# A change to a kernel

A Trainium2 kernel in Tile. Each change is traced through the code before it is run; then its result is given, and at the end why.

## The inputs

From the reference program:

~~~python
D_MODEL = 1024
BATCH = 1
SEQ = 256
DEPTH = 2
D_FF = 2816
EPS = 1e-6
FOURIER_GROUPS = 8
FOURIER_GROUP_DIM = 128
FOURIER_WIDTH = FOURIER_GROUPS * FOURIER_GROUP_DIM
DIL_PAIRS = ((128, 1), (512, 4), (2048, 16))
DIL_HEADS_PER_GROUP = 2
DIL_HEAD_DIM = 64
DIL_HEADS = DIL_HEADS_PER_GROUP * len(DIL_PAIRS)
DIL_WIDTH = DIL_HEADS * DIL_HEAD_DIM
DIL_OUT_WIDTH = DIL_HEADS_PER_GROUP * DIL_HEAD_DIM
DIFF_HEADS = 4
DIFF_HEAD_DIM = 64
DIFF_QK_WIDTH = DIFF_HEADS * 2 * DIFF_HEAD_DIM
DIFF_V_DIM = 2 * DIFF_HEAD_DIM
DIFF_V_WIDTH = DIFF_HEADS * DIFF_V_DIM
SUBLN_EPS = 1e-5
Q_BLOCK = 128
IN_WIDTH = FOURIER_WIDTH + 3 * DIL_WIDTH + 2 * DIFF_QK_WIDTH + DIFF_V_WIDTH
N_BRANCHES = 3
NUM_BUCKETS = 32
MAX_DISTANCE = 1024
N_BIAS_HEADS = DIL_HEADS + DIFF_HEADS
NEG_INF = -1e30
DEPTH_2 = 1
MOBA_HEADS = 8
MOBA_HEAD_DIM = 128
MOBA_WIDTH = MOBA_HEADS * MOBA_HEAD_DIM
MOBA_BLOCK = 256
MOBA_TOPK = 3
MOBA_QCHUNK = 32
ROPE_DIM = MOBA_HEAD_DIM // 4
ROPE_THETA = 500000.0
def setup_inputs(seed=0):
    out = dict(first_inputs(seed))
    for name, value in second_inputs(seed + 1).items():
        if name != "x":
            out[name + "_2"] = value
    return out
def setup_inputs(seed=0):
    import zlib
    import numpy as np
    out = dict(_drawn_inputs(seed))
    spreads = {}
    factors = {}
    for name, (base, spread) in spreads.items():
        noise = np.random.default_rng([zlib.crc32(name.encode()), seed]).standard_normal(out[name].shape)
        drawn = base * np.exp(spread * noise) if base else spread * noise
        out[name] = jnp.asarray(drawn.astype(out[name].dtype))
    for name, factor in factors.items():
        out[name] = (out[name] * factor).astype(out[name].dtype)
    return out
~~~

## The kernel

This version passes the check below. Parts that the changes do not touch are left out, as marked.

~~~python
import math
import numpy as np
import concourse.bacc as bacc
import concourse.bass as bass
import concourse.tile as tile
from concourse import mybir
# ... lines 7 to 12 stand in the diff
AX = mybir.AxisListType
PSUM = bass.MemoryType.PSUM
S, D, L = 256, 1024, 2
# ... lines 16 to 24 stand in the diff
    return [(w, k, c0, c1) for k in range(lo, hi)]
# ... lines 26 to 37 left out
    tiles = [(d, k, 512 * n, 512 * n + 512) for n in range(2) for k in range(22)]
# ... lines 39 to 114 left out
        mid = t // (2 * h) * 2 * h + h
# ... lines 116 to 131 left out
    for ch in dense_chunks():
# ... lines 133 to 165 left out
def build(tc, I, out, tap=None, stop=None, start=None):
    nc = tc.nc
    I = {k[2:]: v for k, v in I.items()}
    V, A, T, G, SP = nc.vector, nc.scalar, nc.tensor, nc.gpsimd, nc.sync
    if tap is None:
        tap = lambda *a: None
    class Stop(Exception):
        pass
    def at(name):
        if stop == name:
            raise Stop
# ... lines 177 to 185 left out
    def enter(name, bufs, **kw):
        p = pool(name, bufs, **kw)
        opened[name] = p
        return p.__enter__()
    def leave(*names):
        for n in names:
            opened.pop(n).__exit__(None, None, None)
    con = enter("con", 1)
    def const(name, src, shape, dt=FT):
# ... lines 195 to 201 left out
    gains = const("gains", I["gains"], [128, 6, 8])
# ... lines 203 to 207 left out
    tables = tc.dram_tile([128, 5120], FT, name="tables")
# ... lines 209 to 244 stand in the diff
            for f in now:
# ... lines 246 to 264 stand in the diff
            V.tensor_tensor(lo, src, hi, OP.subtract)
        else:
            A.activation(hi, src, AF.Copy, scale=scale)
            V.scalar_tensor_tensor(lo, src, scale, hi, op0=OP.mult, op1=OP.subtract)
    def prod(ps, xh, xl, wh, wl, start, stop_):
# ... lines 270 to 285 stand in the diff
        G.tensor_tensor(o, o, mhalf[:, :n], op=OP.pow)
    try:
        dense = []
        off = 0
        for ch in dense_chunks():
            w = width(ch)
            dense.append((bass.AP(tensor=I["dense"].tensor, offset=I["dense"].offset + off, ap=[[w, 128], [1, w]]), w))
            off += 128 * w
        for q in range(4 * NE + 5):
            if q < 4 * NE:
                dense += [(I["exp_in"][q // 4, q % 4, h], 2048) for h in range(2)]
            if q >= 5:
# ... lines 298 to 306 stand in the diff
        adp = enter("ada", 2)
        ad1 = enter("ada1", 1)
        psA = enter("psA", 6, space=PSUM)
        psT = enter("psT", 2, space=PSUM)
        def bank(name="mm"):
            return psA.tile([128, 512], FT, name=name, tag="mm")
        def tbank(name="tp"):
# ... lines 314 to 324 stand in the diff
            dm = ad1.tile([10, 512], FT, name="tb_dm", tag="row")
            G.dma_start(dm, I["dil_mask"])
            c = ad1.tile([128, 8], FT, name="ada_c")
# ... lines 328 to 337 left out
            yield
            tiles = {}
            def load(i):
# ... lines 341 to 351 stand in the diff
                        V.tensor_scalar(acc, w, c[:, 0:1], None, op0=OP.mult)
                    else:
                        V.scalar_tensor_tensor(acc, w, c[:, k:k + 1], acc, op0=OP.mult, op1=OP.add)
# ... lines 355 to 373 left out
        def turned(src, k, n=2):
# ... lines 375 to 380 left out
        def make_xt(X, src, half, gcol=None):
            for k in (4 * half, 4 * half + 2):
# ... lines 383 to 385 left out
                else:
                    for i in range(2):
                        split(X[0][:, k + i], X[1][:, k + i], p[:, 256 * i:256 * i + 256],
# ... lines 389 to 395 stand in the diff
            r = sm.tile([128, 2], FT, name=name)
            V.tensor_tensor(r, ss[:, 0:2], ss[:, 2:4], OP.add)
# ... lines 398 to 402 left out
        class Norm:
            def __init__(self, gcol):
                self.g = gcol
                self.X = new_xt()
                self.ss = sm.tile([128, 4], FT, name="ss")
            def half(self, h):
                make_xt(self.X, x, h, self.g)
                sumsq(self.ss, x, h)
                if h == 1:
                    self.r = rms_of(self.ss, 1e-6)
        def ffn(norm, next_gain):
            X = norm.X
            with pool("ffn", 1) as fp, pool("ffw", 2) as fw:
# ... lines 416 to 421 left out
                for j in range(6):
# ... lines 423 to 425 left out
                    def silu():
# ... lines 427 to 433 stand in the diff
                        pu = [bank("u") for _ in range(2)]
                        step(pu, 0, 4)
# ... lines 436 to 455 left out
                                               op0=OP.mult, op1=OP.mult)
# ... lines 457 to 492 stand in the diff
            mp = enter("mx", 1)
            qk = mp.tile([128, 14, S], FT, name="qk")
# ... lines 495 to 511 left out
            ds_ = (fo.tile([128, 2, 256], FR, name="dsh"), fo.tile([128, 2, 256], FR, name="dsl"))
            dc_ = (fo.tile([128, 256], FR, name="dch"), fo.tile([128, 256], FR, name="dcl"))
# ... lines 514 to 520 stand in the diff
            def row_rstd(dg):
                p = tbank()
                for t in range(2):
                    T.matmul(p[:, 128 * t:128 * t + 128], lhsT=ones, rhs=dg[:, t], start=True, stop=True)
                A.activation(rb, p[:, :S], AF.Copy)
# ... lines 526 to 532 stand in the diff
                        split(dc_[0], dc_[1], dcr)
                    if h == 1:
                        for t in range(2):
                            sl = slice(512 * n, 512 * n + 512)
# ... lines 537 to 549 left out
            def fourier_b(g2, r):
# ... lines 551 to 558 left out
                V.tensor_tensor(y[:, :, 1:128], pc[:, :, 1:128], sn, OP.subtract)
                V.tensor_tensor(y[:, :, 255:128:-1], pc[:, :, 1:128], sn, OP.add)
# ... lines 561 to 573 stand in the diff
                                           op0=OP.mult, op1=OP.mult)
                f = g // 2
                if f < 5:
# ... lines 577 to 579 left out
# ... lines 580 to 588 stand in the diff
            ycT = (vp.tile([128, 4, S], FR, name="ych"), vp.tile([128, 4, S], FR, name="ycl"))
# ... lines 590 to 596 stand in the diff
            V.tensor_tensor(lam[:, 2:3], lam[:, 1:2], lam[:, 0:1], OP.subtract)
            V.tensor_scalar(lam[:, 3:4], lam[:, 2:3], -lam_init, None, op0=OP.add)
            nlam = lam[:, 3:4]
            def dil_unit(s, qt):
# ... lines 601 to 603 left out
                lo = aw.tile([128, 3, 256], FT, name="dlog", tag="lo")
                p = [bank("dsc"), bank("dsc")]
                for i in range(3):
                    T.matmul(p[i // 2][:, 256 * (i % 2):256 * (i % 2) + 256], lhsT=qk[rows, i, q], rhs=qk[rows, 3 + i],
                             start=True, stop=True)
                V.tensor_tensor(lo[:, 0:2], p[0].rearrange("p (a b) -> p a b", a=2), bias[:, s:s + 3:2, c], OP.add)
# ... lines 610 to 615 stand in the diff
                pT = a1.tile([128, 6, 128], FT, name="dpT", tag="pT")
# ... lines 617 to 630 left out
            def diff_unit(h, qt):
# ... lines 632 to 634 left out
                for m in range(2):
                    rows = slice(64 * m, 64 * m + 64)
                    T.matmul(p[m][:, :256], lhsT=qk[rows, 6 + h, q], rhs=qk[rows, 10 + h], start=True, stop=True)
                lo = aw.tile([128, 2, 256], FT, name="flog", tag="lo")
                for m in range(2):
# ... lines 640 to 650 stand in the diff
                V.scalar_tensor_tensor(lo[:, 0], lo[:, 1], f[:, 6:7], lo[:, 0], op0=OP.mult, op1=OP.add)
                yield
                pt = tbank()
                for i in range(2):
                    T.transpose(pt[:, 128 * i:128 * i + 128], lo[:, 0, 128 * i:128 * i + 128], ident)
                aT = a1.tile([128, 2, 128], FT, name="faT", tag="pT")
                A.activation(aT.rearrange("p a b -> p (a b)"), pt[:, :256], AF.Copy)
                yield
                rc, ss, on = yct[qt]
                po = bank("fpv")
                for i in range(2):
# ... lines 662 to 668 stand in the diff
# ... lines 669 to 675 left out
                split(ycT[0][:, :, q], ycT[1][:, :, q], pt.rearrange("p (a b) -> p a b", a=4), sg)
# ... lines 677 to 710 stand in the diff
            tap(f"yb{l}", ybT)
            tap(f"yc{l}", ycT)
            M_t = mp.tile([128, 2, 8, S], FR, name="mrg", tag="bm")
            M = (M_t[:, 0], M_t[:, 1])
            m = mp.tile([128, 2, D], FT, name="m", tag="qk")
            def gated(ps, zz, n, first):
                for t in range(2):
# ... lines 718 to 720 left out
# ... lines 721 to 734 stand in the diff
                    gate(1, zs(0))
# ... lines 736 to 742 stand in the diff
            tap(f"m{l}", m)
            nxt = Norm(next_gain)
# ... lines 745 to 751 stand in the diff
                    if h == 1:
                        sl = slice(512 * n, 512 * n + 512)
# ... lines 754 to 757 left out
        def second_mixer():
# ... lines 759 to 821 left out
            def turn():
                if pend:
                    nat, dst, n = pend.pop(0)
                    for c in (0, 2):
                        p = turned(nat, c)
                        A.activation(two(dst, 4 * n + c), p, AF.Copy)
# ... lines 828 to 834 stand in the diff
# ... lines 835 to 842 left out
            for dst in (kT, mv):
# ... lines 844 to 850 stand in the diff
                        rotate(ps, kT, n)
                    else:
                        for t in range(2):
# ... lines 854 to 860 stand in the diff
                T.matmul(p[:, 0:128], lhsT=qT[:, h, 0:128], rhs=kT[:, h, 0:128], start=True, stop=True)
                T.matmul(p[:, 128:384], lhsT=qT[:, h, 128:256], rhs=kT[:, h], start=True, stop=True)
                e = mw.tile([128, 384], FT, name="me")
                V.tensor_tensor(e[:, 0:128], p[:, 0:128], causal, OP.add)
                V.tensor_copy(e[:, 128:256], p[:, 128:256])
                V.tensor_tensor(e[:, 256:384], p[:, 256:384], causal, OP.add)
                f = mw.tile([128, 8], FT, name="mf")
# ... lines 868 to 873 stand in the diff
                yield
                pt = tbank()
                for i in range(3):
                    T.transpose(pt[:, 128 * i:128 * i + 128], e[:, 128 * i:128 * i + 128], ident)
                pT = mw.tile([128, 3, 128], FT, name="mpT")
                A.activation(pT.rearrange("p a b -> p (a b)"), pt[:, :384], AF.Copy)
                yield
                po = bank("mpv")
                hs = slice(128 * h, 128 * h + 128)
                T.matmul(po[:, 0:128], lhsT=pT[:, 0], rhs=mv[:, 0, hs], start=True, stop=True)
                for i in range(2):
# ... lines 885 to 891 stand in the diff
# ... lines 892 to 895 left out
# ... lines 896 to 919 stand in the diff
# ... lines 920 to 928 left out
            leave("lsw")
# ... lines 930 to 941 stand in the diff
                make_xt(oaT, oa, h)
            leave("mobaw", "moban", "moba")
# ... lines 944 to 952 left out
            def gla_unit(h, t):
# ... lines 954 to 989 left out
                po = bank("go")
                T.matmul(po[:, :256], lhsT=Sc[:, 0], rhs=gv[:, t, vs], start=True, stop=t == 0)
# ... lines 992 to 1006 stand in the diff
                else:
                    bg = zb.tile([128, 512], FT, name="bg")
# ... lines 1009 to 1016 stand in the diff
# ... lines 1017 to 1038 left out
            for n in range(2):
# ... lines 1040 to 1046 stand in the diff
                            make_xt(M, m, 0)
                    gated(ps, 2 * b + n, n, b == 0)
            ps = [[bank("o") for _ in range(2)] for _ in range(2)]
# ... lines 1050 to 1056 stand in the diff
                        sl = slice(512 * n, 512 * n + 512)
# ... lines 1058 to 1064 left out
        def moe(r):
# ... lines 1066 to 1068 left out
            slots = ep.tile([128, SL], FT, name="slots")
            G.dma_start(slots, I["slots"])
            before = ep.tile([128, 128], FT, name="before")
# ... lines 1072 to 1079 left out
            wT = ep.tile([NE, 2, 128], FT, name="wgtT")
# ... lines 1081 to 1089 stand in the diff
            B2 = rp.tile([128, D], FT, name="B2")
# ... lines 1091 to 1169 left out
                def __init__(self, g):
                    self.g = g
                    self.oh = w2.tile([128, 2, 256], FR, name="oh")
                    self.x = xgp.tile([128, 8, 4, 2, SL], FR, name="xgt")
                    self.w = w2.tile([128, 4, 2, 128], FT, name="ohw")
                    self.todo = [lambda k=k: self.gather(k) for k in range(8)] + \
                                [lambda e=e: self.weights(e) for e in (0, 2)]
                    for t in range(2):
                        V.tensor_tensor(self.oh[:, t].rearrange("p (a b) -> p a b", a=4),
                                        rep(pos[:, t, 4 * g:4 * g + 4], SL, 2), rep(slots, 4, 1), OP.is_equal)
# ... lines 1180 to 1205 left out
                def step(self):
                    if self.todo:
                        self.todo.pop(0)()
# ... lines 1209 to 1220 left out
            def combine(e, n):
                g = grp[e // 4]
                for t in range(2):
                    T.matmul(y[t][n], lhsT=g.w[:, e % 4, t], rhs=osb[e, n], start=False, stop=e == NE - 1)
# ... lines 1225 to 1240 stand in the diff
                    pfs[0] = pfp.tile([128, 8, SL], FT, name="pf")
                pf = pfs[0]
                for c in range(4):
                    T.matmul(pf[:, 4 * (c // 2) + 2 * (j % 2) + c % 2], lhsT=hs[:, 128 * c:128 * c + 128], rhs=fold,
                             start=True, stop=True)
                if j % 2 == 0:
                    return
                hf = j // 2
                v = w2.tile([128, 8, SL], FT, name="v")
                V.tensor_tensor(v, pf, rep(ebias[:, e, 8 * hf:8 * hf + 8], SL, 2), OP.add)
                V.tensor_scalar(v, v, 7.0, None, op0=OP.min)
                V.tensor_scalar(v[:, 4:8], v[:, 4:8], -7.0, 1.0, op0=OP.max, op1=OP.add)
# ... lines 1253 to 1277 stand in the diff
                    count = nc.values_load(most[:, 0:1], min_val=0, max_val=S,
                                           skip_runtime_bounds_check_because="a count of at most S tokens")
# ... lines 1280 to 1299 left out
            ys = yp.tile([128, 2, D], FT, name="ys")
# ... lines 1301 to 1388 left out
        def finish(ys, fn):
            ss = sm.tile([128, 4], FT, name="ss")
            for t in range(2):
                V.tensor_tensor(x[:, t], x[:, t], ys[:, t], OP.add)
            for n in range(2):
                sumsq(ss, x, n)
            r = rms_of(ss, 1e-5)
            for t in range(2):
                V.scalar_tensor_tensor(ys[:, t], x[:, t], r[:, t:t + 1], fn, op0=OP.mult, op1=OP.mult)
# ... lines 1398 to 1446 stand in the diff
              finish(ys, fn)
          except Stop:
# ... lines 1449 to 1453 left out
def kernel(**inputs):
    arrays = layout({k: np.asarray(v) for k, v in inputs.items()})
    nc = bacc.Bacc("TRN2", target_bir_lowering=False, num_devices=1)
    I = {k: nc.dram_tensor(k, v.shape, mybir.dt.from_np(v.dtype), kind="ExternalInput").ap() for k, v in arrays.items()}
# ... lines 1458 to 1462 left out
~~~

## The check

Each version is built for the chip and then run in the instruction-level simulator with its race detector on. The run must end, and the outputs must be finite and agree with the reference within bounds. A version can fail by a data race, a semaphore race, a deadlock, NaN or inf, wrong values, a read of memory that it has not written, or a refusal by the build. The simulator fills memory that was never written with NaN and refuses most reads of bytes that still belong to an earlier tile. Tile gives a tile its slot at its first write; tiles of one tag take their slots in the order in which the code first writes them, while other ready work may be reordered; a deadlock over slots is found when the kernel is built.

## Change 1, to the kernel above

~~~diff
--- before.py
+++ after.py
@@ -7,6 +7,7 @@
 from concourse.bass_utils import run_bass_kernel_spmd
 FT = mybir.dt.float32
 FR = mybir.dt.float32r
+BF = mybir.dt.bfloat16
 I32 = mybir.dt.int32
 AF = mybir.ActivationFunctionType
 OP = mybir.AluOpType
@@ -16,9 +17,8 @@
 DFF = 2816
 NE, SL = 32, 64
 NEG = -1e30
-RAW = 2
-MORE = 2
-MOREHL = 1
+RAW, HL = 3, 5
+MORE, MOREHL = 2, 1
 SECOND = 0
 GLA_LEVELS = [1, 2, 4, 8, 16, 32, 64]
 def ks(w, lo, hi, c0, c1):
@@ -209,36 +209,32 @@
     poswgt = tc.dram_tile([2, 128, 2, NE], FT, name="poswgt")
     mods = tc.dram_tile([4, D], FT, name="mods")
     class Stream:
-        def __init__(self, chunks, raw, hl, names, ahead=2):
-            self.ch, self.raw, self.hl = chunks, raw, hl
-            self.nraw, self.ahead = names, ahead
-            self.d = self.c = self.u = 0
+        def __init__(self, chunks, raw, hl):
+            self.ch, self.raw, self.hl = chunks, [raw] * RAW, [hl] * HL
+            self.d = self.c = self.u = self.step = 0
             self.R, self.C = {}, {}
-            self.hook = None
-            self.more = self.morehl = None
-            self.pre, self.post, self.step = [], [], 0
-            self.skip = 0
+            self.pre, self.post = [], []
+            self.side = self.units = None
         def load(self):
             if self.d < len(self.ch):
                 ap, w = self.ch[self.d]
-                p = self.raw
-                if self.more:
-                    p = self.more[self.d % (len(self.more))]
-                r = p.tile([128, 2048], FT, name="raw")
+                r = self.raw[self.d % len(self.raw)].tile([128, 2048], FT, name="raw")
                 SP.dma_start(r[:, :w], ap)
                 self.R[self.d] = r
                 self.d += 1
         def convert(self):
-            i = self.c
-            r, w = self.R.pop(i), self.ch[i][1]
-            p = self.morehl[i % len(self.morehl)] if self.morehl else self.hl
-            h = p.tile([128, 2048], FR, name="wh")
-            lo = p.tile([128, 2048], FR, name="wl")
-            A.activation(h[:, :w], r[:, :w], AF.Copy)
-            V.tensor_tensor(lo[:, :w], r[:, :w], h[:, :w], OP.subtract)
-            self.C[i] = (h, lo)
+            i, h = divmod(self.c, 2)
+            r, w = self.R[i], self.ch[i][1] // 2
+            p = self.hl[self.c % len(self.hl)]
+            hi = p.tile([128, 1024], FR, name="wh")
+            lo = p.tile([128, 1024], FR, name="wl")
+            A.activation(hi[:, :w], r[:, h * w:h * w + w], AF.Copy)
+            V.tensor_tensor(lo[:, :w], r[:, h * w:h * w + w], hi[:, :w], OP.subtract)
+            self.C[self.c] = (hi, lo)
             self.c += 1
-            self.load()
+            if h:
+                del self.R[i]
+                self.load()
         def due(self, q):
             now = [f for n, f in q if n <= self.step]
             q[:] = [(n, f) for n, f in q if n > self.step]
@@ -246,19 +242,25 @@
                 f()
         def later(self, q, n, f):
             q.append((self.step + n, f))
+        def start(self, chunk=0):
+            self.d, self.c, self.u = chunk, 2 * chunk, 2 * chunk
+            for _ in range(RAW):
+                self.load()
         def get(self):
-            if self.u == self.skip:
-                while self.d < min(self.skip + self.nraw, len(self.ch)):
-                    self.load()
             self.step += 1
             self.due(self.pre)
-            while self.c <= min(self.u + self.ahead, len(self.ch) - 1):
+            while self.c < min(self.u + len(self.hl), 2 * len(self.ch)):
                 self.convert()
             self.due(self.post)
-            if self.hook:
-                self.hook()
+            if self.u % 2 == 0:
+                if self.units:
+                    self.units.step()
+            elif self.side:
+                next(self.side, None)
             self.u += 1
             return self.C.pop(self.u - 1)
+    def get():
+        return st.get()
     def split(hi, lo, src, scale=None):
         if scale is None:
             A.activation(hi, src, AF.Copy)
@@ -270,16 +272,22 @@
         T.matmul(ps, lhsT=xh, rhs=wh, start=start, stop=False)
         T.matmul(ps, lhsT=xh, rhs=wl, start=False, stop=False)
         T.matmul(ps, lhsT=xl, rhs=wh, start=False, stop=stop_)
-    def mm_tok(ps, X, W, pieces, w, last, mid=None):
-        xh, xl = X
-        wh, wl = W
-        for t in range(2):
-            if t == 1 and mid:
+    def mm_tok(ps, X, klist, w, last, mid=None):
+        n = len(klist) // 2
+        for h in range(2):
+            wh, wl = get()
+            for t in range(2):
+                sl = slice(128 * t, 128 * t + 128)
+                for i, k in enumerate(klist[h * n:h * n + n]):
+                    prod(ps[t][:, :w], X[0][:, k, sl], X[1][:, k, sl], wh[:, w * i:w * i + w], wl[:, w * i:w * i + w],
+                         k == 0, k == last)
+            if mid and h == 0:
                 mid()
-            for k, o in pieces:
-                sl = slice(128 * t, 128 * t + 128)
-                prod(ps[t][:, :w], xh[:, k, sl], xl[:, k, sl], wh[:, o:o + w], wl[:, o:o + w],
-                     k == 0, k == last)
+    def wide(p, X, lo=0, hi=8):
+        wh, wl = get()
+        for i, k in enumerate(range(lo, hi)):
+            w = slice(128 * i, 128 * i + 128)
+            prod(p, wh[:, w], wl[:, w], X[0][:, k], X[1][:, k], k == 0, k == 7)
     def rms_power(o, ss, scale, eps):
         V.tensor_scalar(o, ss, scale, eps, op0=OP.mult, op1=OP.add)
         n = o.shape[-1]
@@ -298,9 +306,8 @@
                 e, j = divmod(q - 5, 4)
                 dense.append((I["exp_out"][e, j // 2, j % 2], 2048))
         raw = enter("raw", RAW)
-        hl = enter("hl", 3)
-        st = Stream(dense, raw, hl, RAW)
-        get = st.get
+        hl = enter("hl", HL)
+        st = Stream(dense, raw, hl)
         sm = enter("small", 2)
         jk = enter("junk", 1)
         xtp = enter("xt", 1)
@@ -314,11 +321,11 @@
             return psT.tile([128, 512], FT, name=name, tag="tp")
         def two(tile_, k):
             return tile_[:, k:k + 2].rearrange("p a b -> p (a b)")
-        def chunk4(h, w=512):
-            return [(4 * h + i, w * i) for i in range(4)]
+        def chunk4(h):
+            return range(4 * h, 4 * h + 4)
         ada = {"cols": con.tile([128, 2, 8], FT, name="ada_cols")}
         def side_steps():
-            oh = ad1.tile([32, 512], FT, name="tb_oh")
+            oh = ad1.tile([32, 512], FT, name="tb_oh", tag="acc")
             G.dma_start(oh, I["onehot"])
             rb = ad1.tile([32, 10], FT, name="tb_rb")
             G.dma_start(rb, I["rel_bias"])
@@ -341,11 +348,11 @@
                 if i < 96:
                     s, k = divmod(i, 8)
                     tiles[i] = adp.tile([128, 512], FT, name="ada_w")
-                    SP.dma_start(tiles[i], I["ada"][s // 2, k][:, 512 * (s % 2):512 * (s % 2) + 512])
+                    G.dma_start(tiles[i], I["ada"][s // 2, k][:, 512 * (s % 2):512 * (s % 2) + 512])
             load(0)
             load(1)
             for s in range(12):
-                acc = ad1.tile([128, 512], FT, name="ada_acc")
+                acc = ad1.tile([128, 512], FT, name="ada_acc", tag="acc")
                 for k in range(8):
                     w = tiles.pop(8 * s + k)
                     if k == 0:
@@ -389,7 +396,7 @@
                               gcol[:, k + i:k + i + 1])
         def sumsq(ss, src, half):
             for t in range(2):
-                junk = jk.tile([128, 512], FT, name="junk")
+                junk = jk.tile([128, 512], BF, name="junk")
                 A.activation(junk, src[:, t, 512 * half:512 * half + 512], AF.Square,
                              accum_out=ss[:, 2 * half + t:2 * half + t + 1])
         def rms_of(ss, eps, name="rstd", pre=None):
@@ -427,7 +434,7 @@
                         for t in range(2):
                             A.activation(s[:, t, :w], pg[t][:, :w], AF.Silu, scale=norm.r[:, t:t + 1])
                     def step(ps, lo, n):
-                        mm_tok(ps, X, get(), [(lo + i, w * i) for i in range(n)], w, 7)
+                        mm_tok(ps, X, range(lo, lo + n), w, 7)
                     if j == 0:
                         step(pg, 0, 4)
                         norm.half(1)
@@ -457,36 +464,40 @@
                     pend = (j, w, h)
                 nxt = Norm(next_gain) if next_gain is not None else None
                 tiles = [(n, k) for n in range(2) for k in range(22)]
-                for c in range(11):
-                    W = get()
-                    part = tiles[4 * c:4 * c + 4]
-                    for n in range(2):
-                        pcs = [(k, 512 * i) for i, (m, k) in enumerate(part) if m == n]
-                        if not pcs:
-                            continue
-                        if pcs[0][0] == 0:
-                            ps = [bank("d") for _ in range(2)]
-                        mm_tok(ps, hT, W, pcs, 512, 21)
-                        if pcs[-1][0] == 21:
-                            sl = slice(512 * n, 512 * n + 512)
-                            for t in range(2):
-                                V.scalar_tensor_tensor(x[:, t, sl], ps[t], 0.5, x[:, t, sl],
-                                                       op0=OP.mult, op1=OP.add)
-                    if c == 0:
+                for c in range(22):
+                    n, k = tiles[2 * c]
+                    if k == 0:
+                        ps = [bank("d") for _ in range(2)]
+                    wh, wl = get()
+                    for t in range(2):
+                        sl = slice(128 * t, 128 * t + 128)
+                        for i in range(2):
+                            w = slice(512 * i, 512 * i + 512)
+                            prod(ps[t], hT[0][:, k + i, sl], hT[1][:, k + i, sl], wh[:, w], wl[:, w],
+                                 k + i == 0, k + i == 21)
+                    if k == 20:
+                        sl = slice(512 * n, 512 * n + 512)
+                        for t in range(2):
+                            V.scalar_tensor_tensor(x[:, t, sl], ps[t], 0.5, x[:, t, sl], op0=OP.mult, op1=OP.add)
+                    if c == 1:
                         turn(*pend)
-                    if c == 7 and nxt:
+                    if c == 14 and nxt:
                         nxt.half(0)
                 return nxt
         class Steps:
             def __init__(self, units):
-                self.units, self.live = list(units), []
+                self.todo, self.live = list(units), []
             def step(self):
-                if self.units:
-                    self.live.append(self.units.pop(0))
+                if self.todo:
+                    self.live.append(self.todo.pop(0))
                 for u in list(self.live):
                     if next(u, "end") == "end":
                         self.live.remove(u)
-                return bool(self.units or self.live)
+                return bool(self.todo or self.live)
+            def finish(self):
+                while self.step():
+                    pass
+                st.units = None
         def mixer(l, norm, next_gain):
             X = norm.X
             lam_init = 0.8 - 0.6 * math.exp(-0.3 * l)
@@ -514,7 +525,7 @@
             ain = (fo.tile([128, 2, D], FR, name="ah"), fo.tile([128, 2, D], FR, name="al"))
             def after_first():
                 norm.half(1)
-                dg = sm.tile([128, 2, 128], FT, name="diag")
+                dg = mp.tile([128, 2, 128], FT, name="diag")
                 for t in range(2):
                     V.tensor_scalar(dg[:, t], ident, norm.r[:, t:t + 1], None, op0=OP.mult)
                 return dg
@@ -526,7 +537,7 @@
             ps = [[bank("a") for _ in range(2)] for _ in range(2)]
             for h in range(2):
                 for n in range(2):
-                    mm_tok(ps[n], X, get(), chunk4(h), 512, 7)
+                    mm_tok(ps[n], X, chunk4(h), 512, 7)
                     if h == 0 and n == 0:
                         dg = after_first()
                         split(ds_[0], ds_[1], dsr)
@@ -561,13 +572,9 @@
                 split(yaT[0][:, 2 * g2:2 * g2 + 2], yaT[1][:, 2 * g2:2 * g2 + 2], y)
             r = None
             for g in range(0, 14, 2):
-                W = get()
                 p = bank("qk")
                 for i in range(2):
-                    for k in range(8):
-                        o = 1024 * i + 128 * k
-                        prod(p[:, 256 * i:256 * i + 256], W[0][:, o:o + 128], W[1][:, o:o + 128],
-                             X[0][:, k], X[1][:, k], k == 0, k == 7)
+                    wide(p[:, 256 * i:256 * i + 256], X)
                 for i in range(2):
                     isq = g + i < 3 or 6 <= g + i < 10
                     V.scalar_tensor_tensor(qk[:, g + i], p[:, 256 * i:256 * i + 256], 0.125 if isq else 1.0, rb,
@@ -580,9 +587,9 @@
                     r = nr
             leave("fouw", "fourier")
             vp = enter("mv", 1)
-            aw = enter("attw", 2)
-            a1 = enter("att1", 1)
-            zb = enter("zb", 2)
+            aw = enter("attw", 3)
+            a1 = enter("att1", 2)
+            zb = enter("zb", 1)
             vc = vp.tile([128, 2, 512], FT, name="vc")
             vb = vp.tile([128, 2, 384], FT, name="vb")
             ybT = (vp.tile([128, 1, S], FR, name="ybh"), vp.tile([128, 1, S], FR, name="ybl"))
@@ -590,7 +597,7 @@
             ybn = vp.tile([128, 2, 128], FT, name="ybn")
             z = vp.tile([128, 2, 2 * D + 512], FT, name="z")
             lam = vp.tile([128, 4], FT, name="lam")
-            lp = a1.tile([128, 2, 64], FT, name="lamp")
+            lp = a1.tile([128, 2, 64], FT, name="lamp", tag="pT")
             V.tensor_tensor(lp, lv[:, 0:2], lv[:, 2:4], OP.mult)
             V.tensor_reduce(lam[:, 0:2], lp, axis=AX.X, op=OP.add)
             A.activation(lam[:, 0:2], lam[:, 0:2], AF.Exp)
@@ -610,6 +617,7 @@
                 V.tensor_tensor(lo[:, 2], p[1][:, :256], bias[:, 4 + s, c], OP.add)
                 mx = sm.tile([128, 4], FT, name="dmx")
                 V.tensor_reduce(mx[:, 0:1], lo, axis=AX.XY, op=OP.max, negate=True)
+                yield
                 A.activation(lo, lo, AF.Exp, bias=mx[:, 0:1], accum_out=mx[:, 1:2])
                 V.reciprocal(mx[:, 2:3], mx[:, 1:2])
                 yield
@@ -640,11 +648,12 @@
                     V.tensor_tensor(lo[:, m], p[m][:, :256], bias[:, 6 + h, c], OP.add)
                 f = sm.tile([128, 8], FT, name="fst")
                 V.tensor_reduce(f[:, 0:2], lo, axis=AX.X, op=OP.max, negate=True)
+                yield
                 for m in range(2):
                     A.activation(lo[:, m], lo[:, m], AF.Exp, bias=f[:, m:m + 1], accum_out=f[:, 2 + m:3 + m])
                 if h == 0:
                     yct[qt] = (vp.tile([128, 4], FT, name=f"frc{qt}"), vp.tile([128, 4], FT, name=f"fss{qt}"),
-                               a1.tile([128, 4, 128], FT, name="fon"))
+                               vp.tile([128, 4, 128], FT, name="fon"))
                 V.reciprocal(f[:, 4:6], f[:, 2:4])
                 V.tensor_copy(yct[qt][0][:, h:h + 1], f[:, 4:5])
                 V.scalar_tensor_tensor(f[:, 6:7], f[:, 2:3], nlam, f[:, 5:6], op0=OP.mult, op1=OP.mult)
@@ -662,7 +671,7 @@
                     T.matmul(po[:, :128], lhsT=aT[:, i], rhs=vc[:, i, 128 * h:128 * h + 128],
                              start=i == 0, stop=i == 1)
                 V.tensor_scalar(on[:, h], po[:, :128], rc[:, h:h + 1], None, op0=OP.mult)
-                junk = jk.tile([128, 512], FT, name="junk")
+                junk = jk.tile([128, 512], BF, name="junk")
                 A.activation(junk[:, :128], on[:, h], AF.Square, accum_out=ss[:, h:h + 1])
                 if h < 3:
                     return
@@ -677,34 +686,31 @@
             def fin_b():
                 yield
                 yield
+                yield
                 p = turned(ybn, 0, 1)
                 split(ybT[0][:, 0], ybT[1][:, 0], p[:, :S])
             att = Steps([diff_unit(h, qt) for qt in range(2) for h in range(4)] +
                         [dil_unit(s, qt) for qt in range(2) for s in range(2)] + [fin_b()])
+            st.units = att
             for v, w in ((vc, 512), (vb, 384)):
                 ps = [bank("v") for _ in range(2)]
                 for h in range(2):
-                    mm_tok(ps, X, get(), chunk4(h, w), w, 7)
-                    if h == 0:
-                        att.step()
+                    mm_tok(ps, X, chunk4(h), w, 7)
                 for t in range(2):
                     A.activation(v[:, t], ps[t][:, :w], AF.Copy, scale=norm.r[:, t:t + 1])
-                att.step()
             def gate(j, dst):
                 bg = zb.tile([128, 512], FT, name="bg")
                 G.dma_start(bg, bcast_row(I["b_gate"], 512, 3072 * l + 512 * j))
                 ps = [bank("z") for _ in range(2)]
                 for h in range(2):
-                    mm_tok(ps, X, get(), chunk4(h), 512, 7)
-                    att.step()
+                    mm_tok(ps, X, chunk4(h), 512, 7)
                 for t in range(2):
                     V.scalar_tensor_tensor(dst[:, t], ps[t], norm.r[:, t:t + 1], bg, op0=OP.mult, op1=OP.add)
             def zs(i):
                 return z[:, :, 512 * i:512 * i + 512]
             for i, j in enumerate((2, 3, 4, 5, 0)):
                 gate(j, zs(i))
-            while att.step():
-                pass
+            att.finish()
             for i in (0, 1, 2, 3, 4):
                 A.activation(zs(i), zs(i), AF.Sigmoid)
             tap(f"ya{l}", yaT)
@@ -721,14 +727,16 @@
                     else:
                         V.tensor_tensor(zz[:, t], ps[t], zz[:, t], OP.mult)
                         V.tensor_tensor(mm, mm, zz[:, t], OP.add)
-            Wb = get()
             for n in range(2):
                 ps = [bank("yb") for _ in range(2)]
-                mm_tok(ps, ybT, Wb, [(0, 512 * n)], 512, 0)
+                wh, wl = get()
+                for t in range(2):
+                    sl = slice(128 * t, 128 * t + 128)
+                    prod(ps[t], ybT[0][:, 0, sl], ybT[1][:, 0, sl], wh[:, :512], wl[:, :512], True, True)
                 gated(ps, zs(n), n, True)
             for n in range(2):
                 ps = [bank("yc") for _ in range(2)]
-                mm_tok(ps, ycT, get(), chunk4(0), 512, 3)
+                mm_tok(ps, ycT, chunk4(0), 512, 3)
                 gated(ps, zs(2 + n), n, False)
             for n in range(2):
                 if n:
@@ -736,7 +744,7 @@
                     A.activation(zs(0), zs(0), AF.Sigmoid)
                 ps = [bank("ya") for _ in range(2)]
                 for h in range(2):
-                    mm_tok(ps, yaT, get(), chunk4(h), 512, 7)
+                    mm_tok(ps, yaT, chunk4(h), 512, 7)
                     if n == 1 and h == 0:
                         make_xt(M, m, 0)
                 gated(ps, zs(0 if n else 4), n, False)
@@ -745,7 +753,7 @@
             ps = [[bank("o") for _ in range(2)] for _ in range(2)]
             for h in range(2):
                 for n in range(2):
-                    mm_tok(ps[n], M, get(), chunk4(h), 512, 7,
+                    mm_tok(ps[n], M, chunk4(h), 512, 7,
                            mid=(lambda: nxt.half(0)) if h and n else None)
                     if h == 0 and n == 0:
                         make_xt(M, m, 1)
@@ -828,7 +836,7 @@
             ps = [[bank("q") for _ in range(2)] for _ in range(2)]
             for h in range(2):
                 for n in range(2):
-                    mm_tok(ps[n], X, get(), chunk4(h), 512, 7)
+                    mm_tok(ps[n], X, chunk4(h), 512, 7)
                     if h == 0 and n == 0:
                         h1(1)
                     if h == 1:
@@ -844,7 +852,7 @@
                 for n in range(2):
                     ps = [bank("kv") for _ in range(2)]
                     for h in range(2):
-                        mm_tok(ps, X, get(), chunk4(h), 512, 7)
+                        mm_tok(ps, X, chunk4(h), 512, 7)
                         if h == 0:
                             turn()
                     if dst is kT:
@@ -854,7 +862,7 @@
                             A.activation(mv[:, t, 512 * n:512 * n + 512], ps[t], AF.Copy)
             turn()
             tap("mqT", qT)
-            mw = enter("mobaw", 2)
+            mw = enter("mobaw", 3)
             sc = 128 ** -0.5
             def moba_unit(h):
                 p = bank("msc")
@@ -868,6 +876,7 @@
                 V.tensor_reduce(f[:, 0:1], e[:, 0:128], axis=AX.X, op=OP.max, negate=True)
                 V.tensor_reduce(f[:, 1:2], e[:, 128:384], axis=AX.X, op=OP.max, negate=True)
                 V.tensor_scalar(f[:, 0:2], f[:, 0:2], sc, None, op0=OP.mult)
+                yield
                 A.activation(e[:, 0:128], e[:, 0:128], AF.Exp, scale=sc, bias=f[:, 0:1], accum_out=f[:, 2:3])
                 A.activation(e[:, 128:384], e[:, 128:384], AF.Exp, scale=sc, bias=f[:, 1:2], accum_out=f[:, 3:4])
                 V.reciprocal(f[:, 4:6], f[:, 2:4])
@@ -885,7 +894,7 @@
                     T.matmul(po[:, 128:256], lhsT=pT[:, 1 + i], rhs=mv[:, i, hs], start=i == 0, stop=i == 1)
                 for t in range(2):
                     V.tensor_scalar(oa[:, t, hs], po[:, 128 * t:128 * t + 128], f[:, 4 + t:5 + t], None, op0=OP.mult)
-            att = Steps([moba_unit(h) for h in range(8)])
+            att = st.units = Steps([moba_unit(h) for h in range(8)])
             QK = p2.tile([128, 4, 2, S], FT, name="gqk", tag="r0")
             gv = p2.tile([128, 2, D], FT, name="gv", tag="r1")
             lg = (p2.tile([128, 2, 512], FR, name="lgh"), p2.tile([128, 2, 512], FR, name="lgl"))
@@ -896,24 +905,16 @@
             gl = p2.tile([17, S], FT, name="gl")
             V.memset(gl, 1.0)
             for g in range(0, 8, 2):
-                W = get()
                 p = bank("gqk")
                 for i in range(2):
-                    for k in range(8):
-                        o = 1024 * i + 128 * k
-                        prod(p[:, 256 * i:256 * i + 256], W[0][:, o:o + 128], W[1][:, o:o + 128],
-                             X[0][:, k], X[1][:, k], k == 0, k == 7)
-                att.step()
+                    wide(p[:, 256 * i:256 * i + 256], X)
                 hh = g % 4
                 A.activation(QK[:, hh:hh + 2, 1 if g < 4 else 0], p.rearrange("p (a b) -> p a b", a=2), AF.Copy,
                              scale=sc if g < 4 else 1.0)
-            W = get()
             p = bank("glow")
-            for k in range(8):
-                prod(p[:, :S], W[0][:, 128 * k:128 * k + 128], W[1][:, 128 * k:128 * k + 128],
-                     X[0][:, k], X[1][:, k], k == 0, k == 7)
+            for h in range(2):
+                wide(p[:, :S], X, 4 * h, 4 * h + 4)
             V.tensor_copy(gl[0:16], p[0:16, :S])
-            att.step()
             lsw = enter("lsw", 1)
             for t in range(2):
                 pz = bank("gz")
@@ -930,12 +931,10 @@
             for n in range(2):
                 ps = [bank("gv") for _ in range(2)]
                 for h in range(2):
-                    mm_tok(ps, X, get(), chunk4(h), 512, 7)
-                    att.step()
+                    mm_tok(ps, X, chunk4(h), 512, 7)
                 for t in range(2):
                     A.activation(gv[:, t, 512 * n:512 * n + 512], ps[t], AF.Copy)
-            while att.step():
-                pass
+            att.finish()
             tap("oa", oa)
             oaT = (p2.tile([128, 8, S], FR, name="oah"), p2.tile([128, 8, S], FR, name="oal"))
             for h in range(2):
@@ -992,15 +991,14 @@
                 if t == 1:
                     T.matmul(po[:, :256], lhsT=Sc[:, 1], rhs=gv[:, 0, vs], start=False, stop=True)
                 A.activation(ob[:, t, vs], po[:, :256], AF.Copy)
-                junk = jk.tile([128, 512], FT, name="junk")
+                junk = jk.tile([128, 512], BF, name="junk")
                 A.activation(junk[:, :256], ob[:, t, vs], AF.Square, accum_out=obs[:, 4 * t + h:4 * t + h + 1])
-            att = Steps([gla_unit(h, t) for h in range(4) for t in range(2)])
+            att = st.units = Steps([gla_unit(h, t) for h in range(4) for t in range(2)])
             zb = enter("zb", 2)
             for j in range(6):
                 ps = [bank("z") for _ in range(2)]
                 for h in range(2):
-                    mm_tok(ps, X, get(), chunk4(h), 512, 7)
-                    att.step()
+                    mm_tok(ps, X, chunk4(h), 512, 7)
                 if j < 2:
                     for t in range(2):
                         A.activation(gr[:, t, 512 * j:512 * j + 512], ps[t], AF.Copy)
@@ -1009,8 +1007,7 @@
                     G.dma_start(bg, bcast_row(I["b_merge"], 512, 512 * (j - 2)))
                     for t in range(2):
                         V.tensor_tensor(z[:, t, 512 * j - 1024:512 * j - 512], ps[t], bg, OP.add)
-            while att.step():
-                pass
+            att.finish()
             tap("ob", ob)
             rms_power(obs, obs, 1.0 / 256, 1e-5)
             for t in range(2):
@@ -1040,7 +1037,7 @@
                 for b, src in enumerate((oaT, obT)):
                     ps = [bank("y") for _ in range(2)]
                     for h in range(2):
-                        mm_tok(ps, src, get(), chunk4(h), 512, 7)
+                        mm_tok(ps, src, chunk4(h), 512, 7)
                         if n == 0 and b == 0:
                             make_xt(obT, ob, h)
                         if n == 1 and b == 1 and h == 0:
@@ -1050,7 +1047,7 @@
             ss = sm.tile([128, 4], FT, name="ss")
             for h in range(2):
                 for n in range(2):
-                    mm_tok(ps[n], M, get(), chunk4(h), 512, 7)
+                    mm_tok(ps[n], M, chunk4(h), 512, 7)
                     if h == 0 and n == 0:
                         make_xt(M, m, 1)
                     if h == 1:
@@ -1081,9 +1078,8 @@
             most = ep.tile([1, 2], I32, name="most")
             raw2 = enter("raw2", MORE)
             hl2 = enter("hl2", MOREHL)
-            st.more = [raw2] * MORE + [raw] * RAW
-            st.morehl = [hl2] * MOREHL + [hl] * 3
-            st.ahead = 2 + MOREHL
+            st.raw = [raw2] * MORE + [raw] * RAW
+            st.hl = [hl2] * MOREHL + [hl] * HL
             rp = enter("router", 1)
             A2 = rp.tile([128, D], FT, name="A2")
             G.dma_start(A2, bcast_row(mods, D, 2 * D))
@@ -1225,16 +1221,16 @@
             def hidden(e, j):
                 X = grp[e // 4].x
                 ph = hbank("hid")
-                for h in range(2):
+                for h in range(4):
                     wh, wl = get()
-                    for i in range(4):
-                        k = 4 * h + i
+                    for i in range(2):
+                        k = 2 * h + i
                         lhs = X[:, k, e % 4].rearrange("p c s -> p (c s)")
                         T.matmul(ph, lhsT=lhs, rhs=wh[:, 512 * i:512 * i + 512], start=k == 0, stop=False)
                         T.matmul(ph, lhsT=lhs, rhs=wl[:, 512 * i:512 * i + 512], start=False, stop=k == 7)
                 hs = w2.tile([128, 512], FT, name="hs")
                 later(PRE, 1, lambda: A.activation(hs, ph, AF.Copy))
-                later(POST, 2, lambda: folded(e, j, hs))
+                later(POST, 3, lambda: folded(e, j, hs))
             pfs = {}
             def folded(e, j, hs):
                 if j % 2 == 0:
@@ -1253,25 +1249,27 @@
                 V.tensor_tensor(v[:, 4:8], v[:, 4:8], v[:, 0:4], OP.mult)
                 sg = w2.tile([128, 4, SL], FT, name="sg")
                 hi, lo = (act[e][:, 4 * hf:4 * hf + 4, i] for i in range(2))
-                later(PRE, 2, lambda: A.activation(sg, v[:, 0:4], AF.Sigmoid, scale=1.702))
-                later(POST, 2, lambda: V.tensor_tensor(v[:, 4:8], v[:, 4:8], sg, OP.mult))
-                later(PRE, 4, lambda: A.activation(hi, v[:, 4:8], AF.Copy))
-                later(POST, 4, lambda: V.tensor_tensor(lo, v[:, 4:8], hi, OP.subtract))
+                later(PRE, 3, lambda: A.activation(sg, v[:, 0:4], AF.Sigmoid, scale=1.702))
+                later(POST, 3, lambda: V.tensor_tensor(v[:, 4:8], v[:, 4:8], sg, OP.mult))
+                later(PRE, 6, lambda: A.activation(hi, v[:, 4:8], AF.Copy))
+                later(POST, 6, lambda: V.tensor_tensor(lo, v[:, 4:8], hi, OP.subtract))
             pos_ = {}
             def outputs(e, j):
                 n, kh = divmod(j, 2)
                 if kh == 0:
                     pos_[0] = pop.tile([128, 512], FT, name="po")
                 po = pos_[0]
-                wh, wl = get()
-                for i in range(4):
-                    lhs = act[e][:, 4 * kh + i].rearrange("p c s -> p (c s)")
-                    T.matmul(po, lhsT=lhs, rhs=wh[:, 512 * i:512 * i + 512], start=kh + i == 0, stop=False)
-                    T.matmul(po, lhsT=lhs, rhs=wl[:, 512 * i:512 * i + 512], start=False, stop=kh == 1 and i == 3)
+                for h in range(2):
+                    wh, wl = get()
+                    for i in range(2):
+                        k = 4 * kh + 2 * h + i
+                        lhs = act[e][:, k].rearrange("p c s -> p (c s)")
+                        T.matmul(po, lhsT=lhs, rhs=wh[:, 512 * i:512 * i + 512], start=k == 0, stop=False)
+                        T.matmul(po, lhsT=lhs, rhs=wl[:, 512 * i:512 * i + 512], start=False, stop=k == 7)
                 if kh:
                     osb[e, n] = w2.tile([128, 512], FT, name="osb")
                     later(PRE, 1, lambda: A.activation(osb[e, n], po, AF.Copy))
-                    later(POST, 2, lambda: combine(e, n))
+                    later(POST, 3, lambda: combine(e, n))
             for q in range(4 * NE + 5):
                 e, j = divmod(q, 4)
                 if q == 12:
@@ -1398,49 +1396,42 @@
                 SP.dma_start(out[:, t], ys[:, t])
         with tc.manual_schedule():
           try:
-              if start == "moe":
-                  st.d = st.c = st.u = SECOND
-                  st.skip = SECOND
+              if start:
                   for _ in side_steps():
                       pass
-                  leave("ada1", "ada", "xt")
+                  leave("ada1", "ada")
+                  st.start(SECOND)
+              if start == "moe":
+                  leave("xt")
                   ss = sm.tile([128, 4], FT, name="ss")
                   for n in range(2):
                       sumsq(ss, x, n)
                   r = rms_of(ss, 1e-5)
-                  ys, fn = moe(r)
-                  finish(ys, fn)
-                  raise Stop
-              if start == "second":
-                  st.d = st.c = st.u = SECOND
-                  st.skip = SECOND
-                  for _ in side_steps():
+              elif start == "second":
+                  r = second_mixer()
+              else:
+                  st.start()
+                  n = Norm(gains[:, 0])
+                  side = side_steps()
+                  n.half(0)
+                  for l in range(L):
+                      st.side = side
+                      n = ffn(n, gains[:, 3 * l + 1])
+                      st.side = None
+                      tap(f"x{l}a", x)
+                      at(f"x{l}a")
+                      n = mixer(l, n, gains[:, 3 * l + 2])
+                      tap(f"x{l}b", x)
+                      at(f"x{l}b")
+                      st.side = side
+                      n = ffn(n, gains[:, 3 * l + 3] if l + 1 < L else None)
+                      st.side = None
+                      tap(f"x{l}c", x)
+                      at(f"x{l}c")
+                  for _ in side:
                       pass
                   leave("ada1", "ada")
                   r = second_mixer()
-                  tap("x2b", x)
-                  at("x2b")
-                  ys, fn = moe(r)
-                  finish(ys, fn)
-                  raise Stop
-              n = Norm(gains[:, 0])
-              side = side_steps()
-              st.hook = lambda: next(side, None)
-              n.half(0)
-              for l in range(L):
-                  n = ffn(n, gains[:, 3 * l + 1])
-                  tap(f"x{l}a", x)
-                  at(f"x{l}a")
-                  n = mixer(l, n, gains[:, 3 * l + 2])
-                  tap(f"x{l}b", x)
-                  at(f"x{l}b")
-                  n = ffn(n, gains[:, 3 * l + 3] if l + 1 < L else None)
-                  tap(f"x{l}c", x)
-                  at(f"x{l}c")
-              for _ in side:
-                  pass
-              leave("ada1", "ada")
-              r = second_mixer()
               tap("x2b", x)
               at("x2b")
               ys, fn = moe(r)
~~~

### Trace

1. Hunks in order.
- `BF` dtype; `RAW` 2→3; new `HL = 5`.
- `Stream`: a converted unit is now half a chunk, [128, 1024]; pools are chosen by `d % len(raw)` and `c % len(hl)`. `get` converts while `c < u + len(hl)`; it steps `units` on even `u` and `side` on odd `u`.
- `mm_tok` and `wide` fetch for themselves.
- Table steps: tag `acc` shared, ada loads moved to the gpsimd queue. `junk` becomes bf16.
- ffn down loop: 22 halves. `Steps.finish` is added. `diag` moves to `mp`.
- `attw` 3, `att1` 2, `zb` 1; `lamp` takes tag `pT`; `fon` moves to `vp`.
- One `yield` is added in each of `dil_unit`, `diff_unit`, `moba_unit` and `fin_b`; `mobaw` becomes 3.
- MoE: ring lists, halved gets, new delays. Driver restructured.

2. Do the halves cut the chunks correctly? A 512-wide chunk holds four k pieces, so a half holds two. `chunk4(1)` gives k 4,5 then 6,7, with start at k==0 and stop at k==7. At w=256, `step` with eight pieces gives 4×256 = 1024 per half. `vb` gives 2×384 = 768. The qk chunk is 2×8×128, so one `wide` covers one group. `wide(p, X, 4*h, 4*h+4)` at 128 columns reads 512 columns, half of 1024. The `ybT` chunk halves into one 512 block per n.
The down loop has `tiles[2*c]`: c=0 gives (0,0), c=10 gives (0,20), c=11 gives (1,0), c=21 gives (1,20). Start and stop fall at k 0 and k+i 21. All shapes agree with the loops as printed.

3. Do open accumulation groups clear one another? `ps[0]` and `ps[1]` are separate bank tiles. In the qk bank, the first group's eight k finish before the second group's start. The Trainium skill's PSUM page says that a start flag clears written-bits, not data, so the finished first group keeps its sums.

4. Slots of the stream. `start` loads chunks 0, 1 and 2 before the first get. Halves 0 to 4 are then converted. The reads of half 1, the last of chunk 0, precede `load()` of chunk 3, so the third raw slot is not exceeded. At a middle get, half u+4 is written while u..u+3 are live, and u-1 has had its matmuls traced before this get. Five slots suffice.

5. Switch to the larger ring in `moe`. Chunks used: an ffn takes 22+11 = 33, four of them 132. A mixer takes 4+7+2+2+12+1+2+4+4 = 38, two of them 76. The second mixer takes 4+8+4+1+4+12+8+4 = 45. The total is 253, so u = 506 and c = 510. The next get converts 510 and 511: 510 % 6 = 0 goes to `hl2`, and 511 takes the slot of 505 in `hl`. Loads continue at d = 258, and 258 % 5 = 3 is `raw`, where chunk 255 has just been released. No slot is short here.

6. Do attention steps read values before they are written? `st.units = att` comes before `vc`. Each chunk has one even get. Step 1 and step 2 fall in the two `vc` chunks, and `vc` is evacuated before step 3. `diff_unit` now runs scores, exponentials, transposes, then the product with `vc`, so the first read of `vc` is at step 4, after its write. `yct[qt]` is set by h=0 one step before h=1 uses it.

7. `fon` in `vp`, one slot, used for both qt. Unit 3 writes its `on[:, h]` at step 7; unit 4 first writes the new `fon` at step 8, behind older live units in the same step. All diff units shift by the same yield, so the relation is unchanged except for the tail in lines not shown.

8. Lifetimes over the new yield, small tiles. What holds a tile across more steps than its pool has slots?
- `lo` (tag `lo`, 3 slots): written in stage 1, last read by the transposes in stage 3. When unit n writes, unit n-2 has already issued stage 3 because `list(self.live)` runs oldest first. It fits.
- `fst` (`sm`, 2 slots): written in stage 1 and used up in stage 2, since the reciprocal is copied to `yct[qt][0]`. It fits.
- `mf` (`mobaw`, now 3): written in stage 1, read as `f[:, 4 + t:5 + t]` after the product in stage 4. Units n-2, n-1 and n are live together: three slots, three tiles. It fits, and it shows the need.

9. `dmx` is `mx = sm.tile([128, 4], FT, name="dmx")`, and `sm = enter("small", 2)` is unchanged. It is first written by `V.tensor_reduce(mx[:, 0:1], ...)` in stage 1, before the added yield. `V.reciprocal(mx[:, 2:3], mx[:, 1:2])` comes in stage 2, just before a yield. The row factor is not applied in any printed line, so its reader is in the omitted lines behind `pT`. The factor belongs to query rows, which are partitions before the transpose and again in the product's output; after the transpose they are columns. The natural reader is therefore the evacuation of the product, as in `moba_unit`.

10. Run the four dilated units with that reader. Before the change: stage 1 scores and exponentials, stage 2 transposes, stage 3 product. At step n+2, unit 0 finishes stage 3 before unit 2 writes `mx`, so two slots serve.
After it: step n, unit 0 scores. Step n+1, unit 0 exponentials, unit 1 scores; two `dmx` slots are held. Step n+2, unit 0 only transposes, unit 1 exponentials, unit 2 writes a third `dmx`. The slot it needs is freed by unit 0's product evacuation, traced at step n+3 and presumably on the same vector queue. The reduce waits for an instruction behind itself. Under `tc.manual_schedule()` nothing can pull that reader forward.

11. Does the third yield in `fin_b` confirm the stage count? It starts one step after the last dilated unit and reads `ybn` at its stage 4, so the product at stage 4 of the last unit is one step earlier. The old two yields match an old stage 3 in the same way. This supports a further yield in the hidden lines between transposes and product.

12. Remaining places. The MoE has six gets per q instead of three; the new delays (3, then 6) end at 9 gets, below the doubled old 12, and `hs` is read 3 gets after tracing. `junk` is only a discarded output, and `accum_out` stays fp32. In `finish`, `st.units = None` precedes the next assignment. The gpsimd queue may issue the ada loads. The SBUF total cannot be formed from the printed lines.

13. Weighing. The stream ring, accumulation flags and shapes hold. The weak place is `dmx`: a two-slot tag stretched over a four-stage unit, while `mobaw` was raised to three for the same pattern. The last reader is unseen, which leaves some doubt. The forecast is a slot cycle found when the kernel is built.

Verdict before the run: it deadlocks (chance of passing: 27 in 100).

### Result

The version deadlocked.

~~~text
DeadlockException: Deadlock detected!
Tile raw_3124 (needed by I-3125, InstDMACopy from kernel.py::222) is waiting for a slot of tag 'raw' (without tag= or offset=, a tile's tag is its name) of pool 'raw' (bufs=3); all of that tag's slots are held by raw_2927, raw_2994, raw_3051.
Tile bg_3212 (needed by I-3213, InstDMACopy from kernel.py::703) is waiting for a slot of tag 'bg' (without tag= or offset=, a tile's tag is its name) of pool 'zb' (bufs=1); all of that tag's slots are held by bg_3067.
Tile dmx_3106 (needed by I-3107, InstTensorReduce from kernel.py::619) is waiting for a slot of tag 'dmx' (without tag= or offset=, a tile's tag is its name) of pool 'small' (bufs=2); all of that tag's slots are held by dmx_2976, dmx_3033.
If the tiles on a line above must be live at the same time, raise bufs= for their tag or give some of them another tag.
  line 1450, in kernel: with tile.TileContext(nc) as tc:
~~~

## Trying a fix

Step 10 found it, with step 9's small pool: dmx_3106 waits in the reduce on line 619 while dmx_2976 and dmx_3033 hold both slots. The raw and bg lines likely follow from the blocked queue. Three slots cover the added stage; attw already has three and lives long enough.

~~~diff
--- before.py
+++ after.py
@@ -616,5 +616,5 @@
                 V.tensor_tensor(lo[:, 0:2], p[0].rearrange("p (a b) -> p a b", a=2), bias[:, s:s + 3:2, c], OP.add)
                 V.tensor_tensor(lo[:, 2], p[1][:, :256], bias[:, 4 + s, c], OP.add)
-                mx = sm.tile([128, 4], FT, name="dmx")
+                mx = aw.tile([128, 4], FT, name="dmx")
                 V.tensor_reduce(mx[:, 0:1], lo, axis=AX.XY, op=OP.max, negate=True)
                 yield
~~~

With dmx in the attw pool, the third dilated unit has a free slot, and the fourth writes after the first unit's likely last read, because older units step first. In the mixer this costs one small slot more than before. The omitted reader could sit a stage later, and the second mixer and the MoE lie behind the deadlock, so a hidden fault there is the main risk. Chance of passing: 77 in 100.

The patched version passed the check.

The pass confirms that three slots for `dmx` end the deadlock; the patched version was not run on a chip. The reader of `mx` stays unseen, and that `attw` "lives long enough" also rested on left-out lines; the pass bears it out. The patch cures the fault and keeps every added `yield`. It gives up only the space of one more small slot in the mixer.

## Why change 1 failed

That a tile takes its slot at its first write comes from the check's text. That the slot stays held until the tile's last access, here a read, is how Tile releases tiles, and the check's text does not state it. `mx = sm.tile` stood in the passing kernel too. The shorter unit, with no `yield` between the reduce and the exponentials, protected it there: two slots covered the units live at once.

On a chip. The build stops while the instructions are being ordered, so no program exists and nothing reaches a chip.

The trace in hindsight. The forecast was right. Step 10 decided it and holds: it ran the units and reached the third `dmx` write with two slots held. Steps 9, 10 and 11 rest on the left-out reader of `mx`. Step 9 infers it from where the row factor belongs, and step 11 backs the stage count with the third `yield` in `fin_b`. The message confirms the held slots but does not name the reader. Step 7 left the tail of `fon` open; the patched version passed with `fon` unchanged. That version moved `dmx` alone, which shows that no second fault stood behind it for this check.

To carry over. When a `yield` is added inside staggered units under a fixed schedule, recount for every tag first written before it how many units hold a tile between first write and last access. Compare that count with the `bufs` of the pool that tag really uses, small statistics tiles included.
